# A change to a kernel

A Trainium2 kernel in Tile. Each change is traced through the code before it is run; then its result is given, and at the end why.

## The inputs

From the reference program:

~~~python
D_MODEL = 1024
BATCH = 1
SEQ = 256
DEPTH = 1
N_META = 16
HEAD_DIM = 64
ATTN_HEADS = (D_MODEL // 2) // HEAD_DIM
KV_HEADS = 2
GQA_GROUP = ATTN_HEADS // KV_HEADS
ATTN_WIDTH = ATTN_HEADS * HEAD_DIM
KV_WIDTH = KV_HEADS * HEAD_DIM
LRU_WIDTH = D_MODEL // 2
LRU_BLOCKS = 8
LRU_BLOCK = LRU_WIDTH // LRU_BLOCKS
LRU_C = 8.0
CONV_WIDTH = 4
WINDOW = 128
BLOCK = 128
PAD = BLOCK - N_META
MIX_WIDTH = ATTN_WIDTH + LRU_WIDTH
IN_WIDTH = ATTN_WIDTH + 2 * KV_WIDTH + 2 * LRU_WIDTH
D_FF = 4 * D_MODEL
EPS = 1e-6
NEG = -1e30
HEAD_DIM_2 = 128
N_HEADS_MOBA = 8
N_HEADS_GDN = 8
MOBA_WIDTH = N_HEADS_MOBA * HEAD_DIM_2
GDN_WIDTH = N_HEADS_GDN * HEAD_DIM_2
MOBA_BLOCK = 256
MOBA_TOPK = 3
MOBA_Q_CHUNK = 32
GDN_CHUNK = 64
ROPE_THETA = 10000.0
D_FF_2 = -(-8 * D_MODEL // (3 * 256)) * 256
PLE_DIM = 256
IN_SIZES = (MOBA_WIDTH, MOBA_WIDTH, MOBA_WIDTH, 3 * GDN_WIDTH, GDN_WIDTH,
            N_HEADS_GDN, N_HEADS_GDN, D_MODEL, D_MODEL)
IN_WIDTH_2 = int(sum(IN_SIZES))
def setup_inputs(seed=0):
    out = dict(first_inputs(seed))
    for name, value in second_inputs(seed + 1).items():
        if name != "x":
            out[name + "_2"] = value
    return out
def setup_inputs(seed=0):
    import zlib
    import numpy as np
    out = dict(_drawn_inputs(seed))
    spreads = {}
    factors = {'b_a': 30.738, 'b_x': 8.0, 'attn_sinks': 8.0}
    for name, (base, spread) in spreads.items():
        noise = np.random.default_rng([zlib.crc32(name.encode()), seed]).standard_normal(out[name].shape)
        drawn = base * np.exp(spread * noise) if base else spread * noise
        out[name] = __import__('jax').numpy.asarray(drawn.astype(out[name].dtype))
    for name, factor in factors.items():
        out[name] = (out[name] * factor).astype(out[name].dtype)
    return out
~~~

## The kernel

This version passes the check below. Parts that the changes do not touch are left out, as marked.

~~~python
from contextlib import ExitStack
import numpy as np
import concourse.bass as bass
from concourse import mybir
from concourse._compat import with_exitstack
F32 = mybir.dt.float32
F32R = mybir.dt.float32r
BF16 = mybir.dt.bfloat16
AF = mybir.ActivationFunctionType
ALU = mybir.AluOpType
AX = mybir.AxisListType
PSUM = bass.MemoryType.PSUM
P = 128
D = 1024
KD = D // P
T = 256
NM = 16
GW = 544
# ... lines 19 to 31 stand in the diff
VEC = {}
_off = 0
for _n, _w in (("conv_w", 16), ("conv_b", 4), ("b_a", 4), ("b_x", 4), ("lam", 4), ("conv2", 96), ("gdn", 1)):
    VEC[_n] = (_off, _w)
    _off += _w
NVEC = _off
# ... lines 38 to 44 stand in the diff
SAME = dict(act=0.1, dve=0.12, pool=0.1, pe=0.0, dma=0.0)
class Clock:
    def __init__(self):
        self.now = dict.fromkeys(("act", "dve", "pool", "pe", "dma"), 0.0)
        self.done, self.read, self.by = {}, {}, {}
        self.bank, self.user = {}, {}
    def of(self, *tiles):
        return max((self.done.get(t.tensor.name, 0.0) for t in tiles), default=0.0)
    def step(self, eng, cost, outs, ins):
        t = self.now[eng]
        for n in ins:
            t = max(t, self.done.get(n, 0.0) + (HOP if self.by.get(n) != eng else SAME[eng]))
            if n in self.bank:
                t = max(t, self.bank[n] if self.user.get(n) != eng else 0.0)
        for n in outs:
            if n in self.bank:
                t = max(t, self.read.get(n, 0.0), self.done.get(n, 0.0) if self.by.get(n) != eng else 0.0)
        end = t + cost
        self.now[eng] = end - 2.0 if eng == "dma" else end
        for n in ins:
            self.read[n] = max(self.read.get(n, 0.0), end)
            if n in self.bank:
                self.bank[n], self.user[n] = end, eng
        for n in outs:
            self.done[n], self.by[n] = end, eng
class Soon(tuple):
    pass
def parts_of(x):
    n = x.tensor.name
    if not n.startswith("uT"):
        return [n]
    dims = [d[1] for d in x.ap[1:]]
    (k, c), m = divmod(x.offset, TM), dims[0] if len(dims) > 1 else 1
    return [f"{n}.{i}.{j}" for i in range(k // 4, (k + m - 1) // 4 + 1) for j in range(c // P, (c + dims[-1] - 1) // P + 1)]
class Timed:
    def __init__(self, clock, eng, name):
        self.clock, self.eng, self.name = clock, eng, name
    def __getattr__(self, op):
        call = getattr(self.eng, op)
        def f(*args, **kw):
            r = call(*args, **kw)
            aps = [(k, x) for k, x in list(enumerate(args)) + list(kw.items()) if hasattr(x, "tensor")]
# ... lines 87 to 90 left out
            if "dma" in op:
                self.clock.step("dma", 2.0 + 3.1e-6 * n * o.partition_size() * 4, outs, ins)
# ... lines 93 to 116 left out
def griffin_then_moba_gdn_kernel(ctx: ExitStack, tc, a, out):
    nc = tc.nc
    clk = Clock()
    act, dve, pool, pe, dma = (Timed(clk, e, n) for e, n in (
        (nc.scalar, "act"), (nc.vector, "dve"), (nc.gpsimd, "pool"), (nc.tensor, "pe"), (nc.sync, "dma")))
    cp = ctx.enter_context(tc.tile_pool(name="cp", bufs=1))
    wp = ctx.enter_context(tc.tile_pool(name="wp", bufs=NW))
    hp = ctx.enter_context(tc.tile_pool(name="hp", bufs=1))
    pp = ctx.enter_context(tc.tile_pool(name="pp", bufs=8, space=PSUM))
    dp = ctx.enter_context(tc.tile_pool(name="dp", bufs=1, space=bass.MemoryType.DRAM))
# ... lines 127 to 131 left out
    def gt(n=512, dt=F32, nm="g"):
        return hp.tile([P, GW], dt, tag="g", name=nm, bufs=NG)[:, :n]
    def gr(nm="gr"):
        return [gt(dt=F32R, nm=nm) for _ in range(2)]
    def small(nm, shape, bufs=1):
        return hp.tile(list(shape), F32, tag=nm, name=nm, bufs=bufs)
    def a3(ap, n):
        return ap.rearrange("p (a b) -> p a b", a=n)
    def bc4(ap, n=4):
        return ap.unsqueeze(1).to_broadcast([P, n, ap.shape[1]])
    def bcr(ap, n, w=P):
        return ap.unsqueeze(2).to_broadcast([P, n, w])
    def blk(j):
        return slice(j * P, (j + 1) * P)
    def sub(tiles, k):
        if isinstance(tiles, list) and (k // 2 >= len(tiles) or tiles[k // 2] is None):
# ... lines 148 to 155 left out
    def start_of(eng, src):
        return max(clk.now[eng], clk.of(src))
    def copy(dst, src):
        on_dve = start_of("dve", src) + (DCP if src.tensor.name in clk.bank else DHI)
        if on_dve < start_of("act", src):
            dve.tensor_copy(dst, src)
        else:
            act.activation(dst, src, AF.Copy)
    def hilo(src, hi, lo, eng=None):
        copy(hi, src)
        (eng or dve).tensor_tensor(lo, src, hi.bitcast(F32), op=SUB)
    def tr4(src):
        ps = pt()
        for j in range(4):
            pe.transpose(ps[:, blk(j)], src[:, blk(j)], ident)
# ... lines 171 to 177 left out
    def C(n, i=0, w=None):
        o, full = CST[n]
        return cst[:, o + i:o + i + (full if w is None else w)]
# ... lines 181 to 185 left out
    pos = dict(dma=0, prep=0, base=0, use=0, free=0)
# ... lines 187 to 189 left out
    def weight_dma():
        i = pos["dma"]
        if i < len(flat):
            raws[i] = wp.tile([P, D], F32, tag="raw", name="raw", bufs=NR)
            clk.now["dma"] = max([clk.now["dma"]] + lows[i - NR:i - NR + 1] * (i >= NR))
            dma.dma_start(raws[i], flat[i])
            pos["dma"] += 1
            if i in extras:
                extras[i]()
    def split(i, j, src, hi, lo):
        if i < 2:
            return hilo(src, hi, lo, dve if (i, j) == (0, 1) else pool)
        copy(hi, src)
        eng = pool if start_of("pool", hi) + PLO < start_of("dve", hi) else dve
        eng.tensor_tensor(lo, src, hi.bitcast(F32), op=SUB)
    def prep():
        i = pos["prep"]
        if not half:
            assert i < pos["free"] + NW
            while pos["dma"] <= i:
# ... lines 210 to 213 left out
        split(i, 1, *[x[:, 512:D] for x in [raws.pop(i)] + half])
# ... lines 215 to 218 left out
        while pos["dma"] < min(len(flat), pos["prep"] + NR):
# ... lines 220 to 222 left out
    def prefetch():
        while pos["prep"] < min(len(flat), pos["free"] + NW) and (
# ... lines 225 to 227 left out
    def weight(j):
        i = pos["base"] + j
        pos["use"] = max(pos["use"], i + 1)
        while pos["prep"] <= i:
            prep()
        return wts[i]
    def free(j):
        pos["free"] = pos["base"] + j
        for i in [i for i in wts if i < pos["free"]]:
            del wts[i]
    def advance(s):
# ... lines 239 to 241 left out
        else:
            s[0] = () if y is None else y if isinstance(y, (tuple, list)) else (y,)
# ... lines 244 to 248 left out
    def tick(weights=True):
# ... lines 250 to 252 left out
        for s in sides[:]:
            while s in sides and clk.of(*s[0]) + HOP <= clk.now["pe"] + (LEAD if isinstance(s[0], Soon) else SLACK):
# ... lines 255 to 268 left out
    def run():
# ... lines 270 to 277 left out
        while posts or sides:
# ... lines 279 to 281 left out
    def gain(n, scale=None, eng=dma):
# ... lines 283 to 288 left out
    def pow_mhalf(dst, ss, scale, eps, eng):
        r, c = ss.shape
        ms = small("ms", (P, 8), 8)
        eng.tensor_scalar(ms[:r, :c], ss, scale, eps, op0=MUL, op1=ADD)
        pool.tensor_tensor(dst, ms[:r, :c], mhalf[:r, :c], op=ALU.pow)
    def sq_half(ss, j, src):
        r = src.shape[0]
        junk = hp.tile([P, 512], BF16, tag="junk", name="junk", bufs=2)
        act.activation(junk[:r], src, AF.Square, scale=1.0 / 32, accum_out=ss[:r, j:j + 1])
    def rstd(ss, r, eps):
        ms = small("ms", (P, 8), 8)
        dve.scalar_tensor_tensor(ms[:r, 0:1], in0=ss[:r, 0:1], scalar=eps, in1=ss[:r, 1:2], op0=ADD, op1=ADD)
        pool.tensor_tensor(ms[:r, 1:2], ms[:r, 0:1], mhalf[:r, 0:1], op=ALU.pow)
        return ms[:r, 1:2]
    def norm_of(hv, eps=EPS):
        ss = small("ss", (P, 2), 8)
# ... lines 305 to 310 left out
    def u_T(us, dst, col):
        r = us[0].shape[0]
        for j in range(2):
            yield us[j]
            ps = a3(pt(), 4)
            for k in range(4):
                pe.transpose(ps[:, k, :r], us[j][:, blk(k)], ident[:r, :r])
            hilo(ps[:, :, :r], dst[0][:, 4 * j:4 * j + 4, col:col + r], dst[1][:, 4 * j:4 * j + 4, col:col + r])
# ... lines 319 to 322 left out
    def ws_pair(src, rhs, post):
        st = {}
        def fn(m):
            if m == 0:
                st["ps"] = pt()
            w = kview(weight(0), KD)
            for k in range(KD):
                mm3(st["ps"][:, m * T:(m + 1) * T], [x[k] for x in w], when(lambda: rhs(k)), k == 0, k == KD - 1)
                if k % 2:
                    tick()
            if m == 1:
                posts.append(lambda: post(st["ps"]))
        for m in range(2):
            job([src[m]], lambda m=m: fn(m))
    def ws_one(src, rhs, n, post):
# ... lines 338 to 345 left out
        job([src], fn)
# ... lines 347 to 352 left out
    def tok_group(src, u, post):
        st = {}
        def fn(kk):
            if kk == 0:
                st["ps"] = [pt(), pt()]
            for t in range(2):
                tok_mm(st["ps"], t, kk, weight(0), u())
                if kk == 3:
                    posts.append(lambda t=t: post(st["ps"], t))
        for kk in range(4):
            job([src[kk]], lambda kk=kk: fn(kk))
    def tok_split(groups, after=None, cut=()):
        def fn():
            widths = [cut[g] if cut else [512] for g in range(len(groups))]
            ps = [[[pt() for _ in w] for t in range(2)] for w in widths]
            def part(g, t, ks):
                u = U.get("next") or U["u"]
                for kk in ks:
# ... lines 371 to 375 left out
                            posts.append(lambda x=x, cols=cols: groups[g][1]({t: x}, t, *([cols] if cut else [])))
                        c += n
            for t in range(2):
                while not ready[t]:
                    idle()
                if t == 1:
                    U["u"] = U.pop("next")
                    if after:
                        after()
                part(0, t, range(4))
                if len(groups) > 1:
                    part(1, t, range(2))
            if len(groups) > 1:
                free(6)
                for kk in (2, 3):
                    for t in range(2):
                        part(1, t, (kk,))
        job([src[kk] for src, _ in groups for kk in range(4)], fn)
    def when(u):
        while u() is None:
            idle()
        return u()
    def ko1(acc, w, u, j, t, first, last):
        mm3(acc[t][j], [x[:, blk(t)] for x in u], [x[j] for x in w], first, last)
    def ko(acc, src, u, first):
        def fn():
            if first:
                acc[:] = [[pt(), pt()] for t in range(2)]
            w = kview(weight(0), 2)
            for t in range(2):
                for j in range(2):
                    ko1(acc, w, when(u), j, t, first, False)
# ... lines 408 to 413 stand in the diff
            ready.update({0: False, 1: False})
            fin = set()
            for t in range(2):
                for j in range(2):
                    for i in range(n):
                        ko1(acc, kview(weight(i), 2), when(us[i]), j, t, False, i == n - 1)
                        if t and j:
                            free(i + 1)
                        tick()
                    fin.add((t, j))
                    if j == 0:
                        side(chain(acc, t, fin), True)
        job(list(srcs), fn)
    def chain_norm(g1, hv, eps, g2, dst, raw_T=False):
        def chain(acc, t, fin):
            ss = small("ss", (P, 2), 8)
            m = []
            for j in range(2):
                while (t, j) not in fin:
                    yield
                yield Soon([acc[t][j]])
                m.append(gt(nm="m"))
                sq_half(ss, j, acc[t][j])
                dve.tensor_tensor(m[j], acc[t][j], g1[j], op=MUL)
            yield Soon([ss])
            rs = rstd(ss, P, eps)
            yield Soon([rs])
            s2 = small("ss", (P, 2), 8)
            for j in range(2):
                dve.scalar_tensor_tensor(hv[t][j], in0=m[j], scalar=rs, in1=hv[t][j], op0=MUL, op1=ADD)
                if not raw_T:
                    sq_half(s2, j, hv[t][j])
            us = hv[t]
            if not raw_T:
                yield Soon([s2])
                rs = rstd(s2, P, EPS)
                us = []
                yield Soon([rs])
                for j in range(2):
                    us.append(gt(nm="u"))
                    dve.scalar_tensor_tensor(us[j], in0=hv[t][j], scalar=rs, in1=g2[j], op0=MUL, op1=MUL)
            yield from u_T(us, dst(), t * P)
            ready[t] = True
        return chain
    def softplus(dst, src, n):
        e = small("sp_e", (P, 16))[:, :n]
        act.activation(e, src, AF.Abs)
        act.activation(e, e, AF.Exp, scale=-1.0)
        s = small("sp_s", (P, 16))[:, :n]
        dve.tensor_scalar(s, e, 2.0, None, op0=ADD)
        dve.reciprocal(s, s)
        pool.tensor_tensor(s, s, e, op=MUL)
        s2 = small("sp_s2", (P, 16))[:, :n]
        pool.tensor_tensor(s2, s, s, op=MUL)
        p = small("sp_p", (P, 16))[:, :n]
        pool.tensor_scalar(p, s2, 2.0 / 19, None, op0=MUL)
        for c in (17, 15, 13, 11, 9, 7, 5, 3, 1):
            pool.tensor_scalar(p, p, 2.0 / c, None, op0=ADD)
            pool.tensor_tensor(p, p, s if c == 1 else s2, op=MUL)
        pool.tensor_scalar(s, src, 0.0, None, op0=MAX)
        pool.tensor_tensor(dst, s, p, op=ADD)
    def softmax4(parts, scale, sink, norm):
        mx = small("s_m", (P, 4), 4)
        sm = small("s_r", (P, 8), 4)
        for i, (s, src, mask, red) in enumerate(parts):
            dve.scalar_tensor_tensor(s, in0=src, scalar=scale, in1=mask, op0=MUL, op1=ADD)
            for x, (c0, c1) in red:
                dve.tensor_reduce(mx[:, c0:c1], x, axis=AX.X, op=MAX)
# ... lines 482 to 485 left out
        for k, x in enumerate(norm):
            act.activation(x, x, AF.Exp, bias=mx[:, k:k + 1], accum_out=sm[:, k:k + 1])
        if sink is not None:
            dve.tensor_tensor(a3(mx, 2), a3(mx, 2), sink, op=ADD)
            act.activation(sm[:, 4:8], mx, AF.Exp)
        yield sm
        if sink is not None:
            dve.tensor_tensor(sm[:, 0:4], sm[:, 0:4], sm[:, 4:8], op=ADD)
        dve.reciprocal(sm[:, 0:4], sm[:, 0:4])
        for k, x in enumerate(norm):
            eng = pool if k < 2 else dve
            eng.tensor_scalar(x, x, sm[:, k:k + 1], None, op0=MUL)
# ... lines 498 to 500 left out
    e_d = dp.tile([P, 2048], F32, name="e_d")
# ... lines 502 to 512 left out
    dma.dma_start(hh[0], a["x"][0:P, :])
    dma.dma_start(xmt[:NM], a["meta"])
    dma.dma_start(xg[:1], a["rows"][0:1, :])
    dma.dma_start(ident, a["ident"])
    dma.dma_start(praw, a["pT"])
    dve.memset(mhalf, -0.5)
    dve.memset(ones, 1.0)
    hb, nl, spl, c4 = (small(n, (P, w)) for n, w in (("hb", 8), ("nl", 4), ("spl", 4), ("c4", 8)))
# ... lines 521 to 526 left out
    def x_dma():
        dma.dma_start(hh[1], a["x"][P:T, :])
    def vec_dma():
        dma.dma_start(vec, a["vec"])
    def attn_dma():
        dma.dma_start(bcv, a["bc"].partition_broadcast(P))
        dma.dma_start(cst[:, :400], a["cst"][:, :400])
    def cst_dma():
        dma.dma_start(cst[:, 400:], a["cst"][:, 400:])
    extras.update({0: x_dma, 1: vec_dma, 3: lambda: dma.dma_start(wab[0], a["wab"][0]), 4: lambda: dma.dma_start(wab[1], a["wab"][1]),
                   7: attn_dma, 20: cst_dma})
    def start():
        u = U["u"] = uT_tiles()
        for _ in range(NR):
# ... lines 541 to 550 left out
        def square(hv):
            ss = small("ss", (P, 2), 8)
# ... lines 553 to 555 left out
        def scaled(hv, rs, j0=0):
            r = hv[0].shape[0]
            us = [gt(nm="u")[:r] for x in hv]
            for j, x in enumerate(hv):
                dve.scalar_tensor_tensor(us[j], in0=x, scalar=rs, in1=gps[j0 + j][:r], op0=MUL, op1=MUL)
            return us
# ... lines 562 to 595 left out
        def spill():
            lru_consts()
            for t in range(2):
                for j in range(2):
# ... lines 600 to 603 left out
                    dma.dma_start(e_d[:, k * 512:(k + 1) * 512], ev)
# ... lines 605 to 625 left out
    def attn(j):
# ... lines 627 to 634 left out
        sink = bcv[:, j:j + 5:4].unsqueeze(2).to_broadcast([P, 2, 2])
        s = [gt(400), gt(400)]
        pr = [s[b][:, c] for b in range(2) for c in (slice(0, 144), slice(144, 400))]
        yield from softmax4([(s[b], pss[b][:, 0:400], C("mask_a", 0, 400),
# ... lines 639 to 651 left out
        while "vtok" not in S1:
# ... lines 653 to 674 left out
    def xr_post(j, ps):
# ... lines 676 to 682 left out
        for s in (1, 2, 3):
            dve.scalar_tensor_tensor(x[:, s:], in0=ps[:, :TM - s], scalar=V("conv_w", 4 * (3 - s) + j),
                                     in1=x[:, s:], op0=MUL, op1=ADD)
        side(lru_gates(L, j, cols))
    def lru_gates(L, j, cols):
# ... lines 688 to 701 left out
        dve.scalar_tensor_tensor(L["xc"], in0=L["th"][1], scalar=1.0, in1=L["xc"], op0=ADD, op1=MUL)
        yield L["m2"]
        dve.scalar_tensor_tensor(L["m2"], in0=L["m2"], scalar=1.0, in1=L["th"][0], op0=ADD, op1=MUL)
        if j == 1:
            return
        yield [X["m2"] for X in S1["lru"]]
        for X in S1["lru"]:
            act.activation(X["m2"], X["m2"], AF.Sqrt, scale=0.0625)
        yield [X["m2"] for X in S1["lru"]]
        for X in S1["lru"]:
            pool.tensor_tensor(X["xc"], X["xc"], X["m2"], op=MUL)
            for m in range(2):
                c = slice(m * TM, (m + 1) * TM)
                dve.tensor_tensor_scan(X["m2"][:, c], X["at"][:, c], X["xc"][:, c], 0.0, op0=MUL, op1=ADD)
            X["done"] = True
# ... lines 717 to 721 left out
    def rec(c, y, y2):
        yield y2
        dve.tensor_scalar(y2, y2, 0.044715, 1.0, op0=MUL, op1=ADD)
        pool.tensor_tensor(y2, y2, y, op=MUL)
        yield y2
        act.activation(y2, y2, AF.Tanh, scale=float(np.sqrt(2.0 / np.pi)))
        yield y2
        dve.scalar_tensor_tensor(y, in0=y2, scalar=1.0, in1=y, op0=ADD, op1=MUL)
        while "done" not in S1["lru"][c]:
            yield
        yield S1["lru"][c]["m2"]
        pool.tensor_tensor(a3(y, 2), a3(y, 2), a3(S1["lru"][c]["m2"], 2)[:, :, NM:], op=MUL)
        yield y
        t = gr("mixT")
        hilo(y, *t)
        for m in range(2):
            S1["mix"][4 + 2 * c + m] = [x[:, m * T:(m + 1) * T] for x in t]
    for part in FIRST.split():
        c = int(part[1])
        if part[0] == "x":
            ws_one(w1[c], lambda: uc(0, TM), TM, lambda ps, c=c: xr_post(c, ps))
        elif part[0] == "k":
            ws_one(w1[4 + c], lambda: uc(0, TM), TM, lambda ps, c=c: kv_post(c, ps))
        elif part[0] == "q":
            ws_pair(w1[6 + 2 * c:8 + 2 * c], uc(NM, T), lambda ps, c=c: q_post(c, ps))
        else:
            ws_pair(w1[10 + 2 * c:12 + 2 * c], uc(NM, T), lambda ps, c=c: yr_post(c, ps))
    def gains(*names):
        def load():
            for key, n in names:
                new = gain(n)
                if key in G:
                    G[key][:] = new
                else:
                    G[key] = new
        return load
    def new_u():
        if "next" not in U:
            U["next"] = uT_tiles()
        return U["next"]
    def boundary_chain(eps):
        g1, g2 = [None, None], [None, None]
        return g1, g2, chain_norm(g1, h, eps, g2, new_u)
# ... lines 765 to 775 stand in the diff
            posts.append(fn)
            body()
        jobs[-1] = (srcs, wrapped)
    def load_gains(pairs_):
        def load():
            for dst, n in pairs_:
                dst[:] = gain(n)
        return load
    g1, g2, ch = boundary_chain(EPS)
    kouter([a["w1out"][int(c)] for c in MIXED], [lambda c=int(c): S1["mix"][c] for c in MIXED], ch,
           load_gains([(g1, "g_post_mix"), (g2, "g_pre_ffn")]))
    def hm4(t, r, hms):
        ps = tr4(r)
        for c in range(2):
            hilo(a3(ps[:, c * T:(c + 1) * T], 2), *[a3(x, 2)[:, :, blk(t)] for x in hms[c]])
    def ffn(n, first, up, down, chain, load):
        acc = []
        hms = [None] * n
        first(hms)
        def u_of(k):
# ... lines 796 to 810 stand in the diff
    def hm_of(r, c, hms):
        t = gr("hm")
        hilo(r, *t)
        hms[c] = t
    def first1(hms):
        def post(ps, t):
            if t == 0:
                hms[0], hms[1] = gr("hm"), gr("hm")
            x = gt()
            act.activation(x, ps[t], AF.Relu)
            dve.tensor_tensor(x, x, x, op=MUL)
            def g_():
                yield x
                hm4(t, x, hms)
            side(g_())
        tok_split([(a["ff1t"][0], post)])
    def up1(c, hms):
        def post(ps):
            r = gt()
            act.activation(r, ps, AF.Relu)
            dve.tensor_tensor(r, r, r, op=MUL)
            hm_of(r, c, hms)
        ws_pair(a["ff1"][2 * c:2 * c + 2], uc(0, T), post)
    g1, g2, ch = boundary_chain(EPS)
    ffn(16, first1, up1, a["ff2"], ch, load_gains([(g1, "g_post_ffn"), (g2, "ln_pre_mix")]))
# ... lines 836 to 845 stand in the diff
        wba = [x[:, :P] for x in gr()]
        hilo(raw, *wba)
        yield wba
        ps = pt()
        for k in range(KD):
            mm3(ps[:16, 0:T], [x[:, 16 * k:16 * k + 16] for x in wba], uc(0, T)(k), k == 0, k == KD - 1)
        ba = gt()
        copy(ba[:16, 0:T], ps[:16, 0:T])
        yield ba
        ps = pt()
        for t in range(2):
            pe.transpose(ps[:, t * 16:(t + 1) * 16], ba[:16, blk(t)], ident[:16, :16])
        for t in range(2):
            act.activation(hbeta[:, t, :], ps[:, t * 16:t * 16 + 8], AF.Tanh, scale=0.5)
            dve.tensor_tensor(xx[:, t, :], ps[:, t * 16 + 8:t * 16 + 16], bcv[:, 16:24], op=ADD)
        act.activation(ea, bcv[:, 8:16], AF.Exp)
        dve.tensor_scalar(beta, hbeta, 0.5, 0.5, op0=MUL, op1=ADD)
        dve.tensor_scalar(hgn, V("gdn", 0), 0.5, None, op0=MUL)
        yield ea
        softplus(f2(gl), f2(xx), 16)
        yield gl
        for t in range(2):
            dve.scalar_tensor_tensor(gl[:, t, :], in0=gl[:, t, :], scalar=-1.0, in1=ea, op0=MUL, op1=MUL)
        hilo(f2(gl), f2(glr[0]), f2(glr[1]))
        copy(mgt, C("mgt"))
        yield gl
        ps = pt()
        mm(ps[:, 0:16], C("mle"), f2(gl))
        mm(ps[:, 16:32], C("mgt"), f2(gl))
        act.activation(f2(eg), ps[:, 0:16], AF.Exp)
        act.activation(f2(es), ps[:, 16:32], AF.Exp)
        dve.tensor_scalar(neg, eg[:, 1, :], -1.0, None, op0=MUL)
    def rope_half(ps, t, dst):
        x = a3(ps[t], 4)
        dve.tensor_tensor(a3(dst, 4), x, bc4(C("cos", t * P, P)), op=MUL)
        tmp = gt()
        for i in range(2):
            dve.tensor_tensor(a3(tmp, 4)[:, :, 64 * i:64 * i + 64], x[:, :, 64 - 64 * i:128 - 64 * i],
                              bc4(C("sin", t * P + 64 * i, 64)), op=MUL)
        pool.tensor_tensor(dst, dst, tmp, op=ADD)
    def moba2(q, k, v, i, dst):
# ... lines 887 to 889 left out
        for src in (q, k):
            ps = pt()
            for b in range(2):
                for t in range(2):
                    pe.transpose(ps[:, blk(2 * b + t)], src[t][:, c[b]], ident)
# ... lines 895 to 905 left out
        yield from softmax4([(a3(s[t], 2), a3(pss[t][:, 0:2 * n], 2), bc4(m, 2), [(a3(s[t], 2), (2 * t, 2 * t + 2))])
                             for t, n, m in ((0, P, C("mask_c", P, P)), (1, T, C("mask_c")))],
# ... lines 908 to 924 left out
        dst.append(t)
# ... lines 926 to 938 left out
    def tok_args(n, i):
        return a["w2" + n][i], lambda ps, t: tok_post(n, i, ps, t)
# ... lines 941 to 949 left out
    def pa_post(c):
        def post(ps):
            dve.scalar_tensor_tensor(S2["ma"][c], in0=S2["ma"][c], scalar=1.0, in1=ps, op0=ADD, op1=MUL)
        return post
    def z_post(ps):
        th = gt()
        act.activation(th, ps, AF.Tanh, scale=0.5)
        dve.scalar_tensor_tensor(th, in0=th, scalar=1.0, in1=ps, op0=ADD, op1=MUL)
        S2["gz"].append(th)
    def pb_post(c):
        def post(ps):
            tg = S2["tgb"][c]
            dve.scalar_tensor_tensor(tg, in0=tg, scalar=1.0, in1=ps, op0=ADD, op1=MUL)
            pool.tensor_tensor(tg, tg, S2["ma"][c], op=ADD)
# ... lines 964 to 970 left out
    def qkv_post(p, q):
        def post(ps):
            f = S2["f"][p] or dict(heads=(2 * p, 2 * p + 1))
            S2["f"][p] = f
            xc = gt()
            for m in range(2):
                col = 4 * (q * 8 + f["heads"][m])
                o = m * T
                act.activation(xc[:, o:o + T], ps[:, o:o + T], AF.Copy, scale=V("conv2", col + 3))
                for s in (1, 2, 3):
                    dve.scalar_tensor_tensor(xc[:, o + s:o + T], in0=ps[:, o:o + T - s],
                                             scalar=V("conv2", col + 3 - s), in1=xc[:, o + s:o + T],
                                             op0=MUL, op1=ADD)
            th = gt()
            def g_():
                yield xc
                act.activation(th, xc, AF.Tanh, scale=0.5)
                yield th
                dve.scalar_tensor_tensor(xc, in0=th, scalar=1.0, in1=xc, op0=ADD, op1=MUL)
                f["qkv"[q] + "2"] = xc
                if q == 0:
                    gm = gr("gm")
                    h0 = f["heads"][0]
                    for i in range(2):
                        c = glr[i][:, :, h0:h0 + 2].rearrange("p t h -> p h t").unsqueeze(3)
                        pool.tensor_tensor(gm[i].rearrange("p (h t n) -> p h t n", h=2, t=2),
                                           c.to_broadcast([P, 2, 2, P]),
                                           C("mle").unsqueeze(1).unsqueeze(1).to_broadcast([P, 2, 2, P]), op=MUL)
                    yield gm
                    pd = pt()
                    for i in range(2):
                        mm(pd, mgt, gm[i], i == 0, i == 1)
                    f["dec"] = gt()
                    act.activation(f["dec"], pd, AF.Exp)
                if q == 2:
# ... lines 1006 to 1013 stand in the diff
            act.activation(junk[:, blk(j)], ps[:, blk(j)], AF.Square, accum_out=dst[:, j:j + 1])
    def gdn(f, p):
        heads, q2, k2, v2 = f["heads"], f["q2"], f["k2"], f["v2"]
        dec = f.pop("dec")
        h2 = slice(heads[0], heads[0] + 2)
        yield k2
        sk, sq, rk, bk, nk, aq = (small(n, (P, 4), 4) for n in ("sk", "sq", "rk", "bk", "nk", "aq"))
        kt = tr4(k2)
        sums4(kt, sk)
        ks = gt()
        dve.tensor_tensor(a3(ks[:, 0:T], 2), a3(kt, 4)[:, 0::2, :], bcr(es[:, 0, h2], 2), op=MUL)
        yield sk, dec
        dve.tensor_scalar(sk, sk, 4e-6, None, op0=ADD)
        pool.tensor_tensor(rk, sk, mhalf[:, 0:4], op=ALU.pow)
        pg = pt()
        for j in range(4):
            mm(pg[:, blk(j)], k2[:, blk(j)], q2[:, blk(j)])
        atT = gt()
        dve.tensor_tensor(atT, pg, dec, op=MUL)
        pool.tensor_tensor(a3(atT, 4), a3(atT, 4), bc4(C("mle")), op=MUL)
        yield rk
        dve.tensor_tensor(bk, rk, rk, op=MUL)
        dve.scalar_tensor_tensor(nk, in0=sk, scalar=0.5, in1=rk, op0=MUL, op1=MUL)
        dve.tensor_tensor(a3(bk, 2), a3(bk, 2), beta[:, :, h2].rearrange("p t h -> p h t"), op=MUL)
        yield bk
        A = gt()
        pg = pt()
        for j in range(4):
            mm(pg[:, blk(j)], k2[:, blk(j)], k2[:, blk(j)])
        for j in range(4):
            dve.scalar_tensor_tensor(A[:, blk(j)], in0=pg[:, blk(j)], scalar=bk[:, j:j + 1],
                                     in1=dec[:, blk(j)], op0=MUL, op1=MUL)
        def level(lv):
# ... lines 1047 to 1061 stand in the diff
        dve.tensor_tensor(a3(vb, 4), a3(ps, 4), bcr(nk, 4), op=MUL)
        yield q2
        sums4(tr4(q2), sq)
# ... lines 1065 to 1071 stand in the diff
                               w[:, j:j + 1, j + 1:].to_broadcast([32, j, 15 - j]), op=MUL)
# ... lines 1073 to 1094 stand in the diff
            yield M, X
            pq = pt()
            for j in range(4):
                mm(pq[:, blk(j)], M[:, blk(j)], X[:, blk(j)])
            Q = gt()
            copy(Q, pq)
            yield Q
            py = pt()
# ... lines 1103 to 1109 stand in the diff
        pv = pt()
        for i in range(2):
            mm(pv[:, blk(i)], Z[:, blk(2 * i)], vb[:, blk(2 * i)])
        dve.tensor_tensor(a3(vn, 4)[:, 0::2, :], a3(pv[:, 0:T], 2), bcr(bk[:, 0::2], 2), op=MUL)
        yield ks, vn
        pS = pt()
        for i in range(2):
            mm(pS[:, blk(i)], ks[:, blk(i)], vn[:, blk(2 * i)])
        S = ks[:, T:2 * T]
        copy(S, pS[:, 0:T])
        yield S
        pr = pt()
        for i in range(2):
            mm(pr[:, blk(i)], k2[:, blk(2 * i + 1)], S[:, blk(i)])
        for i in range(2):
            mm(pr[:, blk(2 + i)], q2[:, blk(2 * i + 1)], S[:, blk(i)])
        R = gt()
        for i in range(2):
            dve.scalar_tensor_tensor(R[:, blk(i)], in0=pr[:, blk(i)], scalar=neg[:, heads[i]:heads[i] + 1],
                                     in1=vb[:, blk(2 * i + 1)], op0=MUL, op1=ADD)
            act.activation(R[:, blk(2 + i)], pr[:, blk(2 + i)], AF.Copy, scale=eg[:, 1, heads[i]:heads[i] + 1])
        yield R
        pv = pt()
        for i in range(2):
            mm(pv[:, blk(i)], Z[:, blk(2 * i + 1)], R[:, blk(i)])
        dve.tensor_tensor(a3(vn, 4)[:, 1::2, :], a3(pv[:, 0:T], 2), bcr(bk[:, 1::2], 2), op=MUL)
        yield vn
        po = pt()
        for j in range(4):
            mm(po[:, blk(j)], atT[:, blk(j)], vn[:, blk(j)])
        o = gt()
        copy(a3(o, 4)[:, 0::2, :], a3(po, 4)[:, 0::2, :])
        dve.tensor_tensor(a3(o, 4)[:, 1::2, :], a3(po, 4)[:, 1::2, :], a3(R[:, T:], 2), op=ADD)
        yield o
        so, ro = small("so", (P, 4), 2), small("ro", (P, 4), 2)
# ... lines 1145 to 1147 left out
        dve.tensor_tensor(so, so, aq, op=MUL)
        dve.tensor_tensor(so, so, aq, op=MUL)
        pow_mhalf(ro, so, 1.0 / P, EPS, dve)
        yield ro
        dve.tensor_tensor(ro, ro, aq, op=MUL)
# ... lines 1153 to 1155 left out
        while len(S2["gz"]) <= p:
# ... lines 1157 to 1162 left out
    def pairs_of(src, rhs, post, cs=range(4)):
        for c in cs:
            ws_pair(src[2 * c:2 * c + 2], rhs, post(c))
# ... lines 1166 to 1185 left out
    def first2(hms):
        st = {}
        def post_g(ps, t):
            x = gt()
            act.activation(x, ps[t], AF.Tanh, scale=0.5)
            dve.scalar_tensor_tensor(x, in0=x, scalar=1.0, in1=ps[t], op0=ADD, op1=MUL)
            st[t] = x
        def post_u(ps, t):
            if t == 0:
                hms[0], hms[1] = gr("hm"), gr("hm")
            dve.tensor_tensor(st[t], st[t], ps[t], op=MUL)
            def g_():
                yield st[t]
                hm4(t, st[t], hms)
            side(g_())
        tok_split([(a["ffgt"][0], post_g), (a["ffut"][0], post_u)])
    def up2(c, hms):
        st = {}
        def post_g(ps):
            r = st["r"] = gt()
            act.activation(r, ps, AF.Tanh, scale=0.5)
            dve.scalar_tensor_tensor(r, in0=r, scalar=1.0, in1=ps, op0=ADD, op1=MUL)
        def post_u(ps):
            r = st["r"]
# ... lines 1210 to 1215 left out
    def load_e():
        load_gains([(g1, "ln_post_ffn")])()
        g = gain("ln_ple", 0.5)
        def g_():
            for t in range(2):
                ev = [gt(nm="e") for j in range(2)]
                for j in range(2):
                    k = 2 * t + j
                    dma.dma_start(ev[j], e_d[:, k * 512:(k + 1) * 512])
# ... lines 1225 to 1228 left out
                    dve.scalar_tensor_tensor(ev[j], in0=ev[j], scalar=rs, in1=g[j], op0=MUL, op1=MUL)
                E.append(ev)
        side(g_())
    ffn(11, first2, up2, a["ffdown"], chain_norm(g1, h, 4 * EPS, None, new_u, True), load_e)
    def fin(j):
        def post(ps, t, c):
            r = gt()[:, c]
            act.activation(r, ps[t][:, 0:c.stop - c.start], AF.Tanh, scale=0.5)
            dve.scalar_tensor_tensor(r, in0=r, scalar=1.0, in1=E[t][j][:, c], op0=ADD, op1=MUL)
            (dve if t else pool).tensor_tensor(r, r, h[t][j][:, c], op=ADD)
            dma.dma_start(out[blk(t), j * 512 + c.start:j * 512 + c.stop], r)
        return post
    tok_split([(a["wpg"][j], fin(j)) for j in range(2)], cut=([512], [256, 256]))
    run()
def _ws(w):
    k, n = w.shape
    return np.ascontiguousarray(
        w.reshape(k // P, P, n // P, P).transpose(2, 1, 0, 3)).reshape(n // P, P, k)
def _ko(w):
    return np.ascontiguousarray(w.reshape(w.shape[0] // P, P, w.shape[1]))
def _tok(w):
    k, n = w.shape
    return np.ascontiguousarray(
        w.reshape(4, 2, P, n // 512, 512).transpose(3, 0, 2, 1, 4)).reshape(n // 512, 4, P, 1024)
def _constants():
    i = np.arange(P)
    c = {}
    q, k = i[:, None], i[None, :]
    c["mask_a"] = np.concatenate([np.where(q - np.arange(NM)[None, :] < P - NM, 0.0, NEG),
                                  np.where(k <= q, 0.0, NEG)], axis=1)
    c["mask_b"] = np.concatenate([np.where(k > q, 0.0, NEG), np.where(k <= q, 0.0, NEG)], axis=1)
    c["mask_c"] = np.concatenate([np.zeros((P, P)), np.where(k <= q, 0.0, NEG)], axis=1)
# ... lines 1261 to 1271 stand in the diff
    c["cos"] = np.concatenate([cos, cos], 1).reshape(2, P, P).transpose(1, 0, 2).reshape(P, 2 * P)
    c["sin"] = np.concatenate([-sin, sin], 1).reshape(2, P, P).transpose(1, 0, 2).reshape(P, 2 * P)
    return np.ascontiguousarray(np.concatenate([c[n] for n in CST], axis=1).astype(np.float32))
def layout(inp):
    inp = {k: np.asarray(v) for k, v in inp.items()}
    o = {}
    o["x"] = np.ascontiguousarray(inp["x"][0])
    o["meta"] = np.ascontiguousarray(inp["meta_tokens"])
    w = inp["w_in"][0]
    qp = [w[:, 64 * hd:64 * (hd + 1)] for j in range(4) for hd in (j, 4 + j)]
    o["w1in"] = _ws(np.concatenate([w[:, 768:1280], w[:, 512:768]] + qp + [w[:, 1280:1792]], axis=1))
    w = inp["w_out"][0]
    qp = [w[64 * hd:64 * (hd + 1)] for j in range(4) for hd in (j, 4 + j)]
    o["w1out"] = _ko(np.concatenate(qp + [w[512:]], axis=0))
    o["ff1"], o["ff1t"] = _ws(inp["w_ff1"][0]), _tok(inp["w_ff1"][0][:, :512])
    o["ff2"] = _ko(inp["w_ff2"][0])
    wab = np.zeros((P, 8, P), np.float32)
    for i, n in enumerate(("w_a", "w_x")):
        for b in range(8):
            r = 64 * (b % 2)
            wab[r:r + 64, 4 * i + b // 2, r:r + 64] = inp[n][0, b]
    o["wab"] = np.ascontiguousarray(wab.reshape(P, 2, 512).transpose(1, 0, 2))
    w = inp["w_in_2"][0]
    o["w2q"], o["w2k"], o["w2v"] = (_tok(w[:, i * D:(i + 1) * D]) for i in range(3))
    g = w[:, 3072:6144].reshape(D, 3, 4, 256).transpose(0, 2, 1, 3).reshape(D, 3072)
    o["w2qkv"] = _ws(g)
    o["w2z"] = _ws(w[:, 6144:7168])
    o["wba"] = np.ascontiguousarray(w[:, 7168:7184].reshape(8, P, 16).transpose(1, 0, 2)).reshape(P, P)
    o["w2ga"], o["w2gb"] = _ws(w[:, 7184:8208]), _ws(w[:, 8208:9232])
    o["w2pa"], o["w2pb"] = _ws(inp["w_proj_a_2"][0]), _ws(inp["w_proj_b_2"][0])
    o["w2out"] = _ko(inp["w_out_2"][0])
    o["ffg"], o["ffu"] = _ws(inp["w_ffn_gate_2"][0]), _ws(inp["w_ffn_up_2"][0])
# ... lines 1304 to 1307 left out
    o["pT"] = np.ascontiguousarray(inp["p_2"][0, 0].T.reshape(2, P, T).transpose(1, 0, 2)).reshape(P, 512)
# ... lines 1309 to 1311 left out
    o["vec"] = np.ascontiguousarray(np.concatenate(
        [cols(inp["conv_w"][0], 4)] + [cols(inp[n][0], 4) for n in ("conv_b", "b_a", "b_x", "lru_lambda")] + [c2, inp["gdn_norm_2"][0][:, None]], 1))
    o["bc"] = np.concatenate([inp["attn_sinks"][0], inp["a_log_2"][0], inp["dt_bias_2"][0]])
    o["rows"] = np.concatenate([inp[n] for n in (
        "g_pre_mix", "g_post_mix", "g_pre_ffn", "g_post_ffn", "ln_pre_mix_2", "ln_post_mix_2",
        "ln_pre_ffn_2", "ln_post_ffn_2", "ln_ple_2")], axis=0)
    o["cst"] = _constants()
    o["ident"] = np.eye(P, dtype=np.float32)
# ... lines 1320 to 1334 left out
~~~

## The check

Each version is built for the chip and then run in the instruction-level simulator with its race detector on. The run must end, and the outputs must be finite and agree with the reference within bounds. A version can fail by a data race, a semaphore race, a deadlock, NaN or inf, wrong values, a read of memory that it has not written, or a refusal by the build. The simulator fills memory that was never written with NaN and refuses most reads of bytes that still belong to an earlier tile. Tile gives a tile its slot at its first write; tiles of one tag take their slots in the order in which the code first writes them, while other ready work may be reordered; a deadlock over slots is found when the kernel is built.

## Change 1, to the kernel above

~~~diff
--- before.py
+++ after.py
@@ -19,13 +19,14 @@
 TM = T + NM
 EPS = 1e-6
 NEG = -1e30
-NW, NR, NG, TAIL = 9, 3, 38, 5
+NW, NR, NG = 9, 3, 38
+TAILS = [5, 5, 5, 5]
 HOP, AHEAD, SLACK, LEAD, URGENT = 0.2, 1.2, 0.0, 1.4, 2
 ADD, SUB, MUL, MAX = ALU.add, ALU.subtract, ALU.mult, ALU.max
 CST = {}
 _off = 0
 for _n, _w in (("mask_a", 144), ("mask_b", 256), ("mask_c", 256), ("mle", 128), ("mgt", 128),
-               ("lvl", 3 * 128), ("nsl", 128), ("bd", 128), ("eye", 16), ("tri", 128), ("cos", 256), ("sin", 256)):
+               ("lvl", 2 * 128), ("nsl", 128), ("bd", 128), ("cos", 256), ("sin", 256)):
     CST[_n] = (_off, _w)
     _off += _w
 NCST = _off
@@ -38,7 +39,7 @@
 ROWS = {"g_pre_mix": 0, "g_post_mix": 1, "g_pre_ffn": 2, "g_post_ffn": 3, "ln_pre_mix": 4,
         "ln_post_mix": 5, "ln_pre_ffn": 6, "ln_post_ffn": 7, "ln_ple": 8}
 WARM, KEEP = 8, (1, 1)
-DHI, PLO, DCP = 0.0, 0.5, 0.6
+DHI, PLO, DCP = 0.0, 0.5, 1.0
 FIRST = "x0 x1 x2 x3 k0 k1 q0 q1 y0 y1"
 MIXED = "01234567"
 ORDER = "0 ga 1 2 3 pa z gb"
@@ -408,6 +409,7 @@
                     tick()
         job([src], fn)
     ready = {}
+    tails = list(TAILS)
     def ko_tail(acc, srcs, us, chain):
         n = len(srcs)
         def fn():
@@ -765,11 +767,12 @@
     def kouter(src, us, chain, load):
         acc = []
         n = len(us)
-        for c in range(n - TAIL):
+        tail = tails.pop(0)
+        for c in range(n - tail):
             ko(acc, src[c], us[c], c == 0)
             if c == 0:
                 posts_at(load)
-        ko_tail(acc, [src[c] for c in range(n - TAIL, n)], us[n - TAIL:], chain)
+        ko_tail(acc, [src[c] for c in range(n - tail, n)], us[n - tail:], chain)
     def posts_at(fn):
         srcs, body = jobs[-1]
         def wrapped():
@@ -796,15 +799,16 @@
             return lambda: sub(hms, k)
         done = 0
         nd = 2 * n
+        tail = tails.pop(0)
         for c in range(2, n + 1):
             if c < n:
                 up(c, hms)
             if c == 4:
                 posts_at(load)
-            while done < min(2 * c if c > 2 else 2, nd - TAIL) and done < 2 * (c - 1) + (0 if c < n else 2):
+            while done < min(2 * c if c > 2 else 2, nd - tail) and done < 2 * (c - 1) + (0 if c < n else 2):
                 ko(acc, down[done], u_of(done), done == 0)
                 done += 1
-        while done < nd - TAIL:
+        while done < nd - tail:
             ko(acc, down[done], u_of(done), False)
             done += 1
         ko_tail(acc, [down[k] for k in range(done, nd)], [u_of(k) for k in range(done, nd)], chain)
@@ -836,10 +840,12 @@
     beta, hbeta, gl, xx, eg, es = (small(n, (P, 2, 8)) for n in ("beta", "hbeta", "gl", "xx", "eg", "es"))
     glr = [hp.tile([P, 2, 8], F32R, name=f"glr{i}") for i in range(2)]
     mgt = hp.tile([P, P], F32R, name="mgt")
+    zero = small("zero", (16, 16))
     neg, ea, hgn = small("neg", (P, 8)), small("ea", (P, 8)), small("hgn", (P, 1))
     def f2(ap):
         return ap.rearrange("p a b -> p (a b)")
     def gdn_gates():
+        dve.memset(zero, 0.0)
         raw = gt(P)
         act.dma_start(raw, a["wba"])
         yield raw
@@ -1006,8 +1012,10 @@
                     side(gdn(f, p))
             side(g_())
         return post
-    def flat_rows(sc):
-        return sc.rearrange("(j b) (r c) -> (b r) j c", j=4, r=16)
+    def block_rows(sc):
+        return sc.rearrange("(j b) (r c) -> (b r) j c", j=4, r=32)
+    def quarter(sc, i, j):
+        return sc.rearrange("q (r c) -> q r c", r=32)[:, 16 * i:16 * i + 16, 16 * j:16 * j + 16]
     def sums4(ps, dst):
         junk = hp.tile([P, 512], BF16, tag="junk", name="junk", bufs=2)
         for j in range(4):
@@ -1047,15 +1055,20 @@
             m = gt()
             pool.tensor_tensor(a3(m, 4), a3(A, 4), bc4(C("lvl", lv * P, P)), op=MUL)
             return m
-        sc = [dp.tile([32, T], F32, name=f"sc{p}{i}") for i in range(2)]
         X = gt()
         pool.tensor_tensor(a3(X, 4), a3(A, 4), bc4(C("nsl")), op=MUL)
         yield X
-        cmp = small("cmp", (P, 4, 16), 2)
-        dve.tensor_reduce(cmp, X.rearrange("p (j b c) -> p j c b", j=4, b=8), axis=AX.X, op=ADD)
-        dma.dma_start(flat_rows(sc[0]), cmp)
-        w = ks[:32, T:2 * T]
-        dma.dma_start(w, sc[0])
+        cmp = small("cmp", (P, 4, 32), 4)
+        dve.tensor_reduce(cmp, X.rearrange("p (j b c) -> p j c b", j=4, b=4), axis=AX.X, op=ADD)
+        sa, sm, sd, st, sr, sz = (dp.tile(list(d), F32, name=f"{n}{p}") for n, d in (
+            ("sa", (16, 1024)), ("sm", (16, 512)), ("sd", (16, T)), ("st", (16, T)), ("sr", (16, 8, 512)), ("sz", (16, 1024))))
+        dma.dma_start(block_rows(sa), cmp)
+        dma.dma_start(block_rows(sm), cmp[:, :, 16:32])
+        w2 = ks[:32, T:2 * T]
+        w = w2.rearrange("p (r c) -> p r c", r=16)
+        for i in range(2):
+            dma.dma_start(w[16 * i:16 * i + 16], quarter(sa, i, i))
+        dma.dma_start(sr[:, :, 0:T], sm[:, 0:T].unsqueeze(1).to_broadcast([16, 8, T]))
         yield v2
         ps = tr4(v2)
         vb = v2
@@ -1065,7 +1078,6 @@
         yield sq
         dve.tensor_scalar(sq, sq, 4e-6, None, op0=ADD)
         yield w
-        w = w.rearrange("p (r c) -> p r c", r=16)
         for j in range(1, 15):
             tmp = small("tmp", (32, 56), 2)[:, 0:(15 - j) * j].rearrange("p (r c) -> p r c", r=j)
             pool.tensor_tensor(tmp, w[:, 0:j, j:j + 1].to_broadcast([32, j, 15 - j]),
@@ -1073,22 +1085,41 @@
             pool.tensor_tensor(w[:, 0:j, j + 1:], w[:, 0:j, j + 1:], tmp, op=ADD)
             if j % 3 == 0:
                 yield ks
-        dma.dma_start(sc[1], ks[:32, T:2 * T])
-        dma.dma_start(cmp, flat_rows(sc[1]))
+        pool.memset(w2[:, 0:T:17], 1.0)
+        dma.dma_start(sr[:, :, T:], w2[16:32].unsqueeze(1).to_broadcast([16, 8, T]))
+        dma.dma_start(sd, w2[0:16])
+        za, v12, z12 = (small(n, (P, 32), 4) for n in ("za", "v12", "z12"))
+        mz = gt()
+        dma.dma_start(mz, sr.rearrange("q g n -> (q g) n"))
+        dma.dma_start(za, sd.rearrange("q (g n) -> (q g) n", g=8))
+        for i in range(2):
+            dma.dma_start(quarter(sz, i, i), w[16 * i:16 * i + 16])
+        dma.dma_start(quarter(sz, 1, 0), zero.unsqueeze(1).to_broadcast([16, 16, 16]))
         M, ahead = level(0), level(1)
         pool.tensor_tensor(aq, sq, mhalf[:, 0:4], op=ALU.pow)
-        yield cmp, aq
-        pool.tensor_tensor(cmp, cmp, bc4(C("eye")), op=ADD)
+        prod = gt()
+        for src, o, dst in ((za, 0, v12), (v12, T, z12)):
+            yield mz, src
+            pool.tensor_tensor(prod.rearrange("p (r l k) -> p r l k", r=2, l=16),
+                               src.rearrange("p (r k) -> p r k", r=2).unsqueeze(2).to_broadcast([P, 2, 16, 16]),
+                               mz[:, o:o + T].rearrange("p (k l) -> p l k", k=16).unsqueeze(1).to_broadcast([P, 2, 16, 16]),
+                               op=MUL)
+            yield prod
+            dve.tensor_reduce(dst.rearrange("p (r l) -> p r l", r=2), prod.rearrange("p (r l k) -> p r l k", r=2, l=16),
+                              axis=AX.X, op=ADD)
+        dma.dma_start(st.rearrange("q (g n) -> (q g) n", g=8), z12)
+        dma.dma_start(quarter(sz, 0, 1), st.rearrange("q (r c) -> q r c", r=16))
+        dma.dma_start(cmp, block_rows(sz))
         dve.tensor_scalar(aq, aq, float(P) ** -0.5, None, op0=MUL)
         yield cmp
         Z, X = gt(), gt()
-        dve.tensor_tensor(Z.rearrange("p (j b c) -> p j b c", j=4, b=8), cmp.unsqueeze(2).to_broadcast([P, 4, 8, 16]),
-                          C("bd").rearrange("p (b c) -> p b c", b=8).unsqueeze(1).to_broadcast([P, 4, 8, 16]), op=MUL)
-        for lv in range(3):
+        dve.tensor_tensor(Z.rearrange("p (j b c) -> p j b c", j=4, b=4), cmp.unsqueeze(2).to_broadcast([P, 4, 4, 32]),
+                          C("bd").rearrange("p (b c) -> p b c", b=4).unsqueeze(1).to_broadcast([P, 4, 4, 32]), op=MUL)
+        for lv in range(2):
             if lv:
-                M, ahead = ahead, level(2) if lv == 1 else None
+                M = ahead
             yield Z
-            if lv < 2:
+            if lv == 0:
                 dve.transpose(X, Z)
             else:
                 copy(X, tr4(Z))
@@ -1103,7 +1134,7 @@
             for j in range(4):
                 mm(py[:, blk(j)], Q[:, blk(j)], Z[:, blk(j)])
             dve.tensor_tensor(Z, Z, py, op=SUB)
-        del w, cmp
+        del w, w2, cmp, mz, prod
         del A, M, ahead, X, Q, dec
         yield Z, vb
         vn = gt()
@@ -1261,11 +1292,9 @@
     c["mle"] = (q <= k) * 1.0
     c["mgt"] = (q > k) * 1.0
     c["lvl"] = np.concatenate([((q >> (s + 1)) == (k >> (s + 1))) & ((q >> s) & 1 == 0) & ((k >> s) & 1 == 1)
-                               for s in (4, 5, 6)], axis=1) * 1.0
-    c["bd"] = ((q >> 4) == (k >> 4)) * 1.0
+                               for s in (5, 6)], axis=1) * 1.0
+    c["bd"] = ((q >> 5) == (k >> 5)) * 1.0
     c["nsl"] = c["bd"] * (q < k) * -1.0
-    c["eye"] = ((q & 15) == np.arange(16)[None, :]) * 1.0
-    c["tri"] = (k <= q) * 1.0
     inv = np.float32(1.0) / np.float32(10000.0) ** (np.arange(0, P, 2, dtype=np.float32) / np.float32(P))
     ang = np.arange(T, dtype=np.float32)[:, None] * inv.astype(np.float32)[None, :]
     cos, sin = np.cos(ang), np.sin(ang)
~~~

### Trace

**Step 1. The diff, in order.**
- `TAIL` becomes `TAILS = [5, 5, 5, 5]`, popped once in each `kouter` and each `ffn`.
- `CST`: `lvl` shrinks to 2*128; `eye` and `tri` go.
- `DCP` goes from 0.6 to 1.0, which alters which engine `copy` picks.
- New SBUF tile `zero` (16, 16), memset on VectorE in `gdn_gates`.
- `flat_rows` is replaced by `block_rows` (r=32) and `quarter`.
- `gdn`: `cmp` becomes (P,4,32) with bufs 4. DRAM tiles `sa, sm, sd, st, sr, sz` replace `sc`. New `za, v12, z12` (bufs 4). New tag "g" tiles `mz, prod`.
- The merge loop goes from three levels to two, with the transpose branch now `lv == 0`.
- The constants `lvl`, `bd`, `nsl` move to 32-blocks. No PSUM allocation or manual semaphore changes.

**Step 2. Tails.** Printed calls are `kouter` for `w1out`, `ffn(16, ...)` and `ffn(11, ...)`. The `w2out` call lies in omitted lines; if it is one `kouter`, there are four pops. Each gives 5, so `range(n - tail)` and the slices equal the old ones. `tails = list(TAILS)` precedes both functions.

**Step 3. Constants.** `CST` offsets are recomputed from the list, and the first two masks still total 400, so `cst[:, :400]` holds. `level(lv)` reads `C("lvl", lv * P, P)` for lv 0 and 1, inside 256. The printed uses of `eye` and `tri` are gone. `bd` uses `>> 5`, and `nsl` is -1 where q<k in one 32-block.

**Step 4. Packing.** `X` holds N = -A, strictly upper, in 32-blocks. The reduce of `p j c b` with b=4 gives `cmp[p,j,c]` for c in 0..31, shape [128,4,32]; each sum has at most one nonzero term. In `block_rows(sa)`, b steps 1024 and r steps 32; 32*32 = 1024, so `(b r)` merges to 128 rows. For `sm`, b steps 512 and r steps 16; 32*16 = 512, also mergeable. Thus `sa[4j+b]` is a 32x32 block, and `sm[q, 0:T]` is its rows 0..15, columns 16..31, namely N12.
`quarter(sa, i, i)` is [16,16,16] and fills `w[0:16]`, then `w[16:32]`. Both diagonal quarters arrive, so every byte of `w2` is written before the elimination reads it.

**Step 5. Elimination and diagonal.** Trip j=1 updates `w[0:1, 2:]`, with `tmp` needing 14 elements. At j=7 it needs 7*8 = 56, exactly the tile width; at j=14 it needs 14. Does unit diagonal get lost with `eye` removed? `pool.memset(w2[:, 0:T:17], 1.0)` touches 0, 17, ..., 255, which is 16 places, each the diagonal of a 16x16 matrix. It comes after the loop, so the earlier products are unaffected. Partitions are 0..31 in every Pool operation, so no core reads another core's partitions here.

**Step 6. Broadcast and product.** `sr` first half is N12 repeated 8 times; the second half is `w2[16:32]`, Z22. Its two writes cover 0:T and T:512. `mz` is `(q g) n`, q step 4096 = 8*512, so partition 8q+g holds both matrices. `za` takes `sd`, q step 256 = 8*32, so partition 8q+g holds rows 2g and 2g+1 of Z11.
In the product, `src` has free steps (16, 0, 1), `mz` has (0, 1, 16), and the output is contiguous [2,16,16]. Is three free dims legal for a Pool tensor_tensor? The unchanged `gm` product uses [P,2,2,P] in the same form, and the Trainium skill gives tensor_tensor three 3-D patterns, the partition count being carried separately. Memory is SBUF only, so Pool's lack of PSUM access does not matter.
First trip: sum over k of Z11[r,k]*N12[k,l] gives `v12`. Second: times Z22 gives `z12`. Since (I-N) has inverse corner Z11*N12*Z22, no sign is missing.

**Step 7. Is any byte of `sz` unwritten?** (0,0) and (1,1) come from `w`, (1,0) from `zero`, (0,1) from `st`. `st` is completely written by `z12`, [128,32] on `(q g) n`. All four quarters exist before `dma.dma_start(cmp, block_rows(sz))`. `zero` is written by `dve.memset(zero, 0.0)` at the head of `gdn_gates`, ahead of the generator's writes of `beta` and `es`, which `gdn` already needs.

**Step 8. Orders through DRAM.** The Trainium skill warns that two DMAs on one queue are not ordered, and that a dependent one must await the first's completion. Here every scratch buffer is a `dp.tile`, so accesses are tracked as tiles and the waits are generated: `sm` to `sr`, `sr` to `mz`, `z12` to `st` to `sz` to `cmp`. Refilling `cmp` must also follow the earlier DMAs that read it; same tracking. `prod` is rewritten in trip two after the VectorE reduce, again a tracked tile. Pairs do not share scratch.

**Step 9. Merge levels.** Z = `cmp` * `bd` with shapes [P,4,4,32]. At lv 0, Z is 32-block diagonal, so `dve.transpose`, which handles 32x32 blocks, gives the whole transpose. At lv 1 Z has 64-blocks and the code takes `tr4`. `M = ahead` then uses mask s=6. Masks 5 and 6 join 32 to 64 to 128. No third `ahead` is needed.

**Step 10. Slots.** Tag "g" has 38 slots. One `gdn` now holds `mz` and `prod` until their last reads in the product stage, two more tiles than before. At the merge it holds about k2, q2, vb, atT, ks, M, ahead, Z, X, Q: 10. Could overlapping pairs plus `gz`, `ma`, `tgb` pass 38? The interleaving depends on omitted scheduling lines, so the peak cannot be formed. The printed lines show no cycle; this stays open. `za`, `v12`, `z12` and `cmp` have 4 slots for 4 pairs.

**Step 11. Space.** `cmp` +1536 bytes, the three small tags +1536, `zero` +64, `cst` -1088: about 2 KiB net per partition before padding. The full sum needs omitted sizes. `DCP` moves copies between VectorE and ScalarE, both able to read PSUM.

**Step 12. Weighing.** No certain fault appears in the arithmetic, coverage or operands. The remaining risks are a slot deadlock from the two new tiles, then space. The riskiest new access is the read of `sz` into `cmp`; it is closed by the `quarter(sz, 0, 1)` and `quarter(sz, 1, 0)` writes together with tile tracking. The forecast is that the version passes.

Verdict before the run: it passes the check (chance of passing: 76 in 100).

### Result

The version passed the check.

## Why change 1 passed

A near version deadlocked:

~~~text
DeadlockException: Deadlock detected!
Tile cmp_6052 (needed by I-6053, InstTensorReduce from kernel.py::86) is waiting for a slot of tag 'cmp' (without tag= or offset=, a tile's tag is its name) of pool 'hp' (bufs=2); all of that tag's slots are held by cmp_5323, cmp_5673.
If the tiles on a line above must be live at the same time, raise bufs= for their tag or give some of them another tag.
  line 1360, in kernel: with tile.TileContext(nc) as tc:
~~~

From that version to this one (the hunks that bear on the fault; 4 others are left out):

~~~diff
--- before.py
+++ after.py
@@ -1061,8 +1059,8 @@
         pool.tensor_tensor(a3(X, 4), a3(A, 4), bc4(C("nsl")), op=MUL)
         yield X
-        cmp = small("cmp", (P, 4, 32), 2)
+        cmp = small("cmp", (P, 4, 32), 4)
         dve.tensor_reduce(cmp, X.rearrange("p (j b c) -> p j c b", j=4, b=4), axis=AX.X, op=ADD)
-        sa, sm, sd, sz = (dp.tile(list(d), F32, name=f"{n}{p}") for n, d in (
-            ("sa", (16, 1024)), ("sm", (16, 512)), ("sd", (32, T)), ("sz", (16, 1024))))
+        sa, sm, sd, st, sr, sz = (dp.tile(list(d), F32, name=f"{n}{p}") for n, d in (
+            ("sa", (16, 1024)), ("sm", (16, 512)), ("sd", (16, T)), ("st", (16, T)), ("sr", (16, 8, 512)), ("sz", (16, 1024))))
         dma.dma_start(block_rows(sa), cmp)
         dma.dma_start(block_rows(sm), cmp[:, :, 16:32])
@@ -1088,12 +1087,13 @@
                 yield ks
         pool.memset(w2[:, 0:T:17], 1.0)
-        dma.dma_start(sd, w2)
-        za, v12, z12 = (small(n, (P, 32), 2) for n in ("za", "v12", "z12"))
+        dma.dma_start(sr[:, :, T:], w2[16:32].unsqueeze(1).to_broadcast([16, 8, T]))
+        dma.dma_start(sd, w2[0:16])
+        za, v12, z12 = (small(n, (P, 32), 4) for n in ("za", "v12", "z12"))
         mz = gt()
-        dma.dma_start(mz[:, 0:T].rearrange("(q g) n -> q g n", g=8), sm[:, 0:T].unsqueeze(1).to_broadcast([16, 8, T]))
-        dma.dma_start(za, sd[0:16].rearrange("q (g n) -> (q g) n", g=8))
-        dma.dma_start(mz[:, T:].rearrange("(q g) n -> q g n", g=8), sd[16:32].unsqueeze(1).to_broadcast([16, 8, T]))
+        dma.dma_start(mz, sr.rearrange("q g n -> (q g) n"))
+        dma.dma_start(za, sd.rearrange("q (g n) -> (q g) n", g=8))
         for i in range(2):
             dma.dma_start(quarter(sz, i, i), w[16 * i:16 * i + 16])
+        dma.dma_start(quarter(sz, 1, 0), zero.unsqueeze(1).to_broadcast([16, 16, 16]))
         M, ahead = level(0), level(1)
         pool.tensor_tensor(aq, sq, mhalf[:, 0:4], op=ALU.pow)
~~~

The easiest place to break is the slot count of `cmp`. Each `gdn` first writes `cmp` with `dve.tensor_reduce(cmp, ...)` and still needs it after `dma.dma_start(cmp, block_rows(sz))`, when `dve.tensor_tensor(Z...)` reads it. The new product stage lies between, and it yields on `mz`, `za`, `v12` and `prod`, so neighbouring generators can start.

`small("cmp", (P, 4, 32), 4)` gives one slot to each of the four head pairs, so no pair's first write waits for another pair's release. The near version had 2. Its message names a third tile, `cmp_6052`, needed by I-6053, an `InstTensorReduce`, with both slots held by `cmp_5323` and `cmp_5673`. The message does not print the rest of the cycle. Likely that reduce was written on VectorE ahead of the earlier pairs' `Z` products, which read and release `cmp` on the same engine.

The kernel before the change also had 2 slots for `cmp`. Likely its shorter chain, with no product stage, let an earlier `cmp` be released before the third was needed; no printed order shows this. The same edit gives `za`, `v12` and `z12` 4 slots; whether 2 would have stopped them is not run.

The deciding rule comes from the message: a tile waits while its tag's slots are all held.

On a chip. No chip run of this version is shown, and a pass in the simulator leaves that open.

The trace in hindsight. Steps 4 to 7 and 9 settle the arithmetic and the coverage of `sz`. The step that bears on the near failure is step 10, with "have 4 slots for 4 pairs", stated in one line and not tied to the lifetime of `cmp`. Step 12 instead named the read of `sz` into `cmp` as the riskiest access. The recount of step 11 holds: 1536 + 1536 + 64 - 1088 = 2048 bytes. Step 10's count of tag "g" rested on left-out scheduling lines, and step 2 assumed one further `kouter`. The pass settles that the 38 "g" slots and the space suffice in this build.

To carry over. When a change lengthens the stretch between a tile's first write and last read inside interleaved generators, compare its tag's `bufs` with the number of generators that can be live at once.
